# A change to a kernel

A Trainium2 kernel in raw Bass. Each change is traced through the code before it is run; then its result is given, and at the end why.

## The inputs

From the reference program:

~~~python
D_MODEL = 1024
BATCH = 1
SEQ = 128
DEPTH = 4
DEC_BATCH = 1
DEC_SEQ = 128
PAST_LEN = 128
GRID_W = 64
N_MIXERS = 3
N_DN = (DEPTH + 2) // 3
N_SC = (DEPTH + 1) // 3
N_NA = DEPTH // 3
N_DENSE = (DEPTH + 1) // 2
N_MOE = DEPTH // 2
DN_DK = 128
DN_DV = 128
DN_HEADS = D_MODEL // DN_DK
DN_CONV = 3
DN_CHUNK = 64
SC_CONV = 3
NA_HD = 64
NA_HEADS = D_MODEL // NA_HD
WIN_H = 8
WIN_W = 16
NA_QB = WIN_W
NA_KB = 2 * WIN_W
D_FF = 2816
N_EXPERTS = 8
TOP_K = 2
D_FF_EXPERT = 1408
EPS = 1e-6
NEG_INF = -1e30
kernel_name = "hybrid_diffusion_trunk_step"
~~~

The reference program's inputs, by name, type and shape:

~~~text
x_prompt: float32 [1, 128, 1024]
x_sample: float32 [1, 128, 1024]
state_dn: float32 [1, 2, 2, 8, 128, 128]
cache_na_k: float32 [1, 1, 16, 128, 64]
cache_na_v: float32 [1, 1, 16, 128, 64]
c: float32 [1, 1024]
c_ctx: float32 [1024]
ada_w: float32 [4, 1024, 6144]
ada_b: float32 [4, 6144]
norm_mix: float32 [4, 1024]
norm_ffn: float32 [4, 1024]
dn_w_in: float32 [2, 1024, 4096]
dn_w_ab: float32 [2, 1024, 32]
dn_conv: float32 [2, 3, 3072]
dn_a_log: float32 [2, 2, 8]
dn_dt_bias: float32 [2, 2, 8]
dn_norm: float32 [2, 128]
dn_w_out: float32 [2, 1024, 1024]
sc_w_in: float32 [1, 1024, 3072]
sc_conv: float32 [1, 3, 1024]
sc_w_out: float32 [1, 1024, 1024]
na_w_qkv: float32 [1, 1024, 3072]
na_q_norm: float32 [1, 64]
na_k_norm: float32 [1, 64]
na_rpb: float32 [1, 16, 15, 31]
na_w_out: float32 [1, 1024, 1024]
ff_w_gu: float32 [2, 1024, 5632]
ff_w_down: float32 [2, 2816, 1024]
moe_router: float32 [2, 1024, 8]
moe_w_gu: float32 [2, 8, 1024, 2816]
moe_w_down: float32 [2, 8, 1408, 1024]
~~~

## The kernel

This version passes the check below. Parts that the changes do not touch are left out, as marked.

~~~python
from contextlib import ExitStack
import numpy as np
import concourse.bass as bass
from concourse import mybir
ALU = mybir.AluOpType
ACT = mybir.ActivationFunctionType
AX = mybir.AxisListType
F32 = mybir.dt.float32
P = 128
DM = 1024
KC = DM // P
T = 128
# ... lines 13 to 24 left out
SCR = {"dn": 5, "na": 3}
LEV = 6
# ... lines 27 to 34 left out
assert len(ROUND_CAP) == COLS
CAND = 3 * NE
KIND = ["dn", "sc", "na", "dn"]
C_ID, C_ONE, C_TF, C_TB, C_BLK, C_NAM, C_IDC, C_LEV = 0, 128, 256, 384, 512, 640, 768, 832
C_RK = C_LEV + LEV * 2 * HB
# ... lines 40 to 42 left out
def shape_constants():
# ... lines 44 to 53 left out
    c[:, C_BLK:C_BLK + P] = (i // HD) == (j // HD)
    qc, kc = i % GRID_W, j % GRID_W
    start = np.clip(qc - WIN_W // 2, 0, GRID_W - WIN_W)
    c[:, C_NAM:C_NAM + P] = np.where((kc >= start) & (kc < start + WIN_W), 0.0, NEG)
    i, j = np.arange(P)[:, None] % HB, np.arange(HB)[None, :]
    c[:, C_IDC:C_IDC + HB] = i == j
    def below(i, j, b):
        return ((i // (2 * b)) == (j // (2 * b))) & ((i // b) % 2 == 1) & ((j // b) % 2 == 0)
    for l in range(LEV):
        m = [-1.0 * below(i, j, 1 << l), -1.0 * below(j, i, 1 << l)]
        for d in range(2):
            x = C_LEV + (2 * l + d) * HB
            c[:, x:x + HB] = m[1 - d if l == 0 else d]
    c[:, C_RK:C_RK + NE * NE] = (np.arange(NE)[:, None] > np.arange(NE)[None, :]).reshape(-1)
    return c
# ... lines 69 to 89 stand in the diff
        self.first, self.slot, self.before, self.arrived = [], [], [], []
        self.scratch, self.scratch_before, self.moe_slot, self.moe_before = {}, {}, {}, {}
        self.ada = {}
        holder, landed, ptr, held, k = [None] * SLOTS, [0] * SLOTS, 0, [], 0
        def add(n, dmas):
            nonlocal ptr
            for _ in range(n):
                while ptr in held:
                    ptr = (ptr + 1) % SLOTS
                landed[ptr] += 16 * dmas
                self.slot.append(ptr)
                self.before.append(holder[ptr])
                self.arrived.append(landed[ptr])
                holder[ptr] = ("unit", len(self.slot) - 1)
                ptr = (ptr + 1) % SLOTS
        for l in range(DEPTH):
            f = {"in": {}, "out": {}}
            if KIND[l] != "sc":
                n = SCR[KIND[l]]
# ... lines 109 to 112 left out
                self.scratch_before[l] = ("moe" if any(k == "moe" for k, _ in kinds) else
                                          max([m for _, m in kinds], default=None))
            for name, i in sequence(l):
                (self.ada if name == "ada" else f[name])[i] = len(self.slot)
                add(1, 1)
            if KIND[l] != "sc":
# ... lines 119 to 132 left out
DN_LAYERS = [l for l in range(DEPTH) if KIND[l] == "dn"]
def trunk(nc, a, outs):
    y_p, y_s, new_dn, new_k, new_v = outs
    with ExitStack() as ctx:
# ... lines 137 to 155 left out
        ps = ctx.enter_context(nc.psum_tensor("ps", [P, 8, 512], F32))
# ... lines 157 to 166 left out
        def wk(off, *dims):
            n = int(np.prod(dims))
            assert off + n <= 10240
# ... lines 170 to 175 left out
        def scratch(l, off, *dims):
            s0, n = PLAN.scratch[l], SCR[KIND[l]]
            v = ring[:, s0:s0 + n, :].rearrange("p s n -> p (s n)")[:, off:off + int(np.prod(dims))]
            assert off + int(np.prod(dims)) <= n * SLOT
# ... lines 180 to 217 left out
        piece = [wk(W4, 1024), wk(W4 + 1024, 1024), wk(0, 1024)]
# ... lines 219 to 234 left out
        p_pro, p_ss, p_gu, p_ab, p_at = (sem("p_" + n) for n in ("pro", "ss", "gu", "ab", "at"))
        d_ae, d_ar = sem("d_ae"), sem("d_ar")
        piece_in = [sem(f"piece_in{b}") for b in range(BUFS)]
        d_pan, p_as = sem("d_pan"), sem("p_as")
# ... lines 239 to 247 left out
        d_bias = sem("d_bias")
        d_gate, d_fin, d_nx = sem("d_gate"), sem("d_fin"), sem("d_nx")
        d_dec, d_qd, d_m, d_r0, d_v = (sem("d_" + n) for n in ("dec", "qd", "m", "r0", "v"))
        d_max, d_p, d_pt = (sem("d_" + n) for n in ("max", "p", "pt"))
        a_chain, a_pro, a_sq, a_rs, a_h, a_pj, a_sl, a_silu, a_l2sq, a_l2n, a_l2r, a_gate = (
            sem("a_" + n) for n in ("chain", "pro", "sq", "rs", "h", "pj", "sl", "silu", "l2sq", "l2n", "l2r", "gate"))
        a_dec, a_qe, a_ut, a_y, a_z, a_o = (sem("a_" + n) for n in ("dec", "qe", "ut", "y", "z", "o"))
        a_exp, a_pt, a_mix = (sem("a_" + n) for n in ("exp", "pt", "mix"))
        o_z, filled = sem("o_z"), sem("filled")
        moe_in = [sem(f"moe_in{x}") for x in range(SLOTS)]
        moe = {n: sem(f"m_{n}") for n in
             ("p_gu", "p_tr", "p_dn", "p_ga", "p_ht", "p_rt", "p_yt", "p_gd", "p_td",
              "a_silu", "a_at", "a_y", "a_xg", "a_ht", "a_lg", "a_lo", "a_sd", "a_td",
              "d_act", "d_y", "d_g", "d_xg", "d_ht", "d_sel", "d_np", "d_lg", "d_idx", "d_yt", "d_ad", "y_out", "o_but",
              "p_bt", "p_sc", "a_bt", "d_bk", "d_yr", "d_res",
# ... lines 263 to 272 stand in the diff
        VT0, KT0 = {0: 0, 2: 4, 3: 8}, {0: 0, 2: 2, 3: 4}
        MIX0 = {0: 0, 1: 4, 3: 8}
        SMALL = {0: 48, 1: 64, 3: 112}
        FFN0 = {0: 0, 2: 22}
        FB = [0, 1, 7]
        GU_FREE = {0: 1, 1: 2, 4: 3, 5: 4, 2: 5, 3: 6, 6: 5, 7: 6}
        DN_FREE = {8: 2, 9: 3, 10: 4}
        GATE, UP, GATE_D, UP_D = [0, 4, 6], [1, 5, 7], 2, 3
        PG, PU = [0, 2, 0], [1, 3, 1]
        D_PARTS = {1: [(0, 0, 0, 256), (1, 256, 0, 128)], 2: [(1, 0, 128, 128), (2, 128, 0, 256)]}
        D_AT = {(9, 0): (1, 0), (10, 0): (1, 1), (9, 1): (1, 2), (10, 1): (2, 0), (9, 2): (2, 1), (10, 2): (2, 2)}
        ROWS = [64, 64, 64, 64, 73, 24, 2, 73]
        def last_in(j):
            return 3 if j >= 3 else {0: 2, 1: 2, 2: 5}[j]
        def nth(hd, k, per):
            return 2 * per * (hd // 2) + 2 * k + hd % 2 + 1
        def head(l, j, p):
            h = 2 * j + p
            return h, 2 * (j % 2) + p, H * DN_LAYERS.index(l) + h, (2, 6)[j % 2] + p, 4 + p
# ... lines 292 to 314 left out
        def ROWS512(l, core=False):
            if KIND[l] == "na" and not core:
                return scratch(l, 4096, 512)
            return hT[:, 4:6, :].rearrange("p k n -> p (k n)") if core else scratch(l, 4608, 512)
        def CB(l, b): return scratch(l, 520 * b, 2, 2, 130)
        def CY(l, b): return scratch(l, 1040 + 512 * b, 2, NT)
        def SQ(l, b): return scratch(l, (7168 if KIND[l] == "na" else 2560) + 512 * b, 512)
        def RS(l, b): return scratch(l, (8192 if KIND[l] == "na" else 3584) + 512 * b, 512)
# ... lines 323 to 330 left out
        def _(sp):
# ... lines 332 to 361 left out
            def rows(i):
                n, k = PLAN.ada[i], i % ADA_K
                l, t = ORDER[i // ADA_K] // ADA_T, ORDER[i // ADA_K] % ADA_T
                slot_free(n)
                sp.dma_start(ring[:, PLAN.slot[n], 0:2048],
                             a["ada_w"][l, k * P:(k + 1) * P, 2048 * t:2048 * (t + 1)]) \
# ... lines 368 to 374 left out
            for l in range(DEPTH):
                f = PLAN.first[l]
                w_in, w_out = {"dn": (a["dn_w_in"][l // 3], a["dn_w_out"][l // 3]),
                               "sc": (a["sc_w_in"][0], a["sc_w_out"][0]),
                               "na": (a["na_w_qkv"][0], a["na_w_out"][0])}[KIND[l]]
                for name, i in sequence(l):
                    if (l, name, i) == (0, "in", 0):
                        sp.dma_start(cst[:, C_TF:NCONST], a["consts"][:, C_TF:NCONST]).then_inc(consts_in, 16)
                    if name == "ada":
                        rows(i)
                    elif name == "in":
                        c = 4 * (i % 3) + i // 3 if KIND[l] == "sc" else i
# ... lines 387 to 451 left out
        def _(po):
# ... lines 453 to 467 left out
            def dn_small(j):
                po.dma_start(wab[:], a["dn_w_ab"][j].rearrange("(k p) n -> p k n", p=P)).then_inc(small_in, 16)
                po.dma_start(arow[0:1, 0:16], a["dn_a_log"][j:j + 1].rearrange("o d h -> o (d h)")) \
                    .then_inc(small_in, 16)
                po.dma_start(arow[0:1, 16:32], a["dn_dt_bias"][j:j + 1].rearrange("o d h -> o (d h)")) \
                    .then_inc(small_in, 16)
            def dn_states(l):
                i, j = DN_LAYERS.index(l), l // 3
                if isinstance(PLAN.scratch_before[l], int):
                    po.wait_ge(unit_done, PLAN.scratch_before[l] + 1)
                for d in range(2):
                    po.dma_start(S0(l)[:, d], a["state_dn"][0, j, d].rearrange("h k v -> k h v")) \
                        .then_inc(s0_in, 16)
                for h in range(H):
                    po.wait_ge(a_o, H * i + h + 1)
# ... lines 483 to 499 stand in the diff
            def experts(l):
                i = l // 2
                def fetch(dst, x, landed):
                    for g in range(2):
                        po.indirect_dma_start(dst[:, g, :], None, y_rows,
                                              bass.IndirectOffsetOnAxis(ap=rows_at[:, g, x:x + 1], axis=0)) \
                            .then_inc(landed[g], 16)
                po.wait_ge(moe["y_out"], (i + 1) * NARROW * 64 + 64)
                po.tensor_tensor(tick[0:1, :], iota[0:1, 0:1], iota[0:1, 0:1], ALU.mult).then_inc(moe["o_but"], 1)
                po.wait_ge(moe["d_idx"], i + 1)
                po.wait_ge(moe["o_but"], i + 1)
                po.wait_ge(filled, 16 * RND)
                fetch(y_lo, 1, [moe["lo_in"]] * 2)
                fetch(y_hi, 0, [moe["hi_in0"], moe["hi_in1"]])
            po.wait_ge(unit_done, PLAN.first[0]["in"][0] + 1)
# ... lines 515 to 529 left out
            assert PLAN.scratch_before[2] == "moe"
# ... lines 531 to 556 left out
        def _(pe):
# ... lines 558 to 572 left out
            ada_next, ada_turned = [0], [0]
            def ada_turn(tr, buf):
                t = ada_turned[0]
                ada_turned[0] += 1
                pe.wait_ge(d_ae, t + 1)
                for c in range(4):
                    ins = pe.transpose(ps[:, tr, c * P:(c + 1) * P], buf[:, c * P:(c + 1) * P], ident)
                ins.then_inc(p_at, 1)
            def ada(acc, tr=None, buf=None):
                i = ada_next[0]
                ada_next[0] += 1
                n, k = PLAN.ada[i], i % ADA_K
                if k == 0 and tr is None:
                    pe.wait_ge(d_ae, i // ADA_K)
                elif k == 0 and ada_turned[0] < i // ADA_K:
                    ada_turn(tr, buf)
                arrive(n)
                for q in range(4):
                    ins = mm(ps[32 * q:32 * q + 2, acc, :], csil[:, :, k],
                             ring[:, PLAN.slot[n], 512 * q:512 * q + 512], k == 0, k == ADA_K - 1)
                ins.then_inc(unit_done, 1)
            def norm(s):
# ... lines 595 to 599 left out
                pe.wait_ge(d_ar, ada_turned[0])
                for _ in range(6):
# ... lines 602 to 615 left out
            def out_proj(l):
                def mixed(k):
                    if KIND[l] == "na":
# ... lines 619 to 621 left out
                pe.wait_ge(d_ar, ada_turned[0])
# ... lines 623 to 625 left out
                for ks in (range(6), range(6, KC)):
                    for c in range(2):
                        for k in ks:
                            if c == 0:
                                mixed(k)
# ... lines 631 to 642 left out
            def deltanet(l):
# ... lines 644 to 661 left out
                def gates_sums():
                    pe.wait_ge(d_gate, 3 * i + 2)
                    if l == 0:
                        pe.wait_ge(d_ar, ada_turned[0])
# ... lines 666 to 678 left out
                for w in range(16):
# ... lines 680 to 685 left out
                    if l == 0:
                        ada(7, 6, ROWS512(l))
# ... lines 688 to 700 left out
                if l == 0:
                    ada_turn(7, ROWS512(l))
                k_turned(0)
                k_turned(1)
                pe.wait_ge(d_ar, ada_turned[0])
# ... lines 706 to 722 left out
                def s_kk(h, w, hd, X, Y):
                    if h >= 2:
                        pe.wait_ge(a_ut, nth(hd - 2, LEV - 1, LEV))
# ... lines 726 to 730 left out
                def s_ks(j):
                    if j == 0 or l == 0:
                        pe.wait_ge(d_ar, ada_turned[0])
                    for h in (2 * j, 2 * j + 1):
                        for d in range(2):
                            ins = mm(cols(ZB, 2 * (h % 2) + d), kT[:, h, P:NT], S0(l)[:, d, h, :])
# ... lines 737 to 753 left out
                def s_w(lev):
                    def f(h, w, hd, X, Y):
                        pe.wait_ge(a_ut, nth(hd, lev - 1, LEV))
# ... lines 757 to 760 left out
                def s_ut(lev):
                    def f(h, w, hd, X, Y):
                        pe.wait_ge(d_m, nth(hd, lev - 1, LEV - 1))
                        last = lev == LEV - 1
# ... lines 765 to 773 left out
                def s_y(h, w, hd, X, Y):
                    pe.wait_ge(a_ut, nth(hd, LEV - 1, LEV))
                    pe.wait_ge(d_r0, hd + 1)
# ... lines 777 to 783 left out
                def s_z(j):
                    last = head(l, j, 1)[2] + 1
                    pe.wait_ge(d_r0, last + (2 if j + 1 < PAIRS else 0))
                    if l == 0:
                        pe.wait_ge(d_ar, ada_turned[0])
                    pe.wait_ge(a_y, last)
                    for p in range(2):
                        w = head(l, j, p)[1]
                        for c, src, dst in half:
                            ins = mm(ps[dst, ZB, (2 * p + c % 2) * P:(2 * p + c % 2 + 1) * P], AT(l, w)[src, c, dst],
                                     MM(l, w)[src, c, :])
                    ins.then_inc(p_z, 1)
                def s_tz(h, w, hd, X, Y):
                    pe.wait_ge(a_z, hd + 1)
                    for c, src, dst in half:
                        ins = mm(ps[dst, X, c * P:(c + 1) * P], UT(l, w)[dst, 1, c, :], TT(l, w)[dst, c, :], False,
                                 True, skip_group_check=True)
                    ins.then_inc(p_tz, 1)
                def s_o(h, w, hd, X, Y):
                    pe.wait_ge(d_v, hd + 1)
                    for g in range(2):
                        terms = [(MM(l, w)[:, 2 * d + g, :], QD(l, w)[:, 2 * d + g, :]) for d in range(2)]
                        if g == 1:
                            terms += [(S0(l)[:, d, h, :], QE(l, w)[:, d, :]) for d in range(2)]
                        for t, (x, y) in enumerate(terms):
                            mm(cols(X, g), x, y, t == 0, t == len(terms) - 1)
# ... lines 810 to 822 stand in the diff
                both(s_gc, 0)
                for j in range(PAIRS + 1):
                    new, old = j < PAIRS, j > 0
# ... lines 826 to 857 stand in the diff
                u = PLAN.first[l]["in"]
                for n in range(12):
                    j, part = n // 3, n % 3
                    if n >= 2:
                        m = n - 2
                        if m % 3 == 2:
                            pe.wait_ge(d_prod, m // 3 + 1)
                        else:
                            pe.wait_ge(a_pj, PJ0[l] + 2 * (m // 3) + m % 3 + 1)
                    project(u[n], n % 2, hT, 2 * l if n == 0 else None)
                pe.wait_ge(a_pj, PJ0[l] + 8)
            def attention(l):
                u = PLAN.first[l]["in"]
                def ctx_turned():
                    pe.wait_ge(ctx_in, 32)
                    pe.wait_ge(d_ar, ada_turned[0])
                    for m in range(2):
                        for c in range(4):
                            ins = pe.transpose(ps[:, 6 + m, c * P:(c + 1) * P],
                                               kctok[:, (4 * m + c) * P:(4 * m + c + 1) * P], ident)
                        ins.then_inc(p_ct, 1)
                def v_turned(n):
                    pe.wait_ge(a_pj, PJ0[l] + 9 + n)
                    if n >= 2:
                        pe.wait_ge(d_vt, VT0[l] + n - 1)
                    for c in range(4):
                        g, ch = c // 2, 2 * n + c % 2
                        ins = pe.transpose(ps[:, 4 + n % 2, c * P:(c + 1) * P],
                                           mixT[:, ch, g * P:(g + 1) * P], ident)
                    ins.then_inc(p_vt, 1)
                def k_turned(m):
                    pe.wait_ge(d_l2, L20[l] + 7 + m)
# ... lines 890 to 895 stand in the diff
                    project(u[w], w % 2, hT, 2 * l if w == 0 else None)
                    if 1 <= w <= 8:
                        sums(l, w - 1, 2 + (w - 1) % 2, blk64)
                    elif w == 9:
                        v_turned(0)
                    elif w == 10:
                        ctx_turned()
                        v_turned(1)
                        k_turned(0)
                    elif w == 11:
                        v_turned(2)
                        k_turned(1)
                v_turned(3)
                pe.wait_ge(d_ct, 2)
                pe.wait_ge(d_kt, KT0[l] + 2)
                pe.wait_ge(d_bias, 1)
                pe.wait_ge(d_ar, ada_turned[0])
# ... lines 913 to 922 left out
                def turned(j):
                    pe.wait_ge(d_p, j + 1)
                    if j >= 1:
                        pe.wait_ge(a_pt, j)
                        pe.wait_ge(d_pt, j)
                    for hh in range(2):
                        for t in range(3):
                            ins = pe.transpose(ps[:, 4 + hh, t * P:(t + 1) * P],
                                               SS(j % 2)[:, hh, t * P:(t + 1) * P], ident)
                    ins.then_inc(p_pt, 1)
                def values(j):
                    p = j % 2
                    pe.wait_ge(a_pt, j + 1)
                    pe.wait_ge(d_pt, j + 1)
                    if j >= 1:
                        pe.wait_ge(a_mix, j)
                    for hh in range(2):
                        r, h = slice(64 * hh, 64 * hh + 64), 2 * j + hh
                        c = slice(h * HD, (h + 1) * HD)
                        mm(ps[r, 6, P:NT], na_vtok[:, 1, c], PT(p)[:, hh, 0:P], True, False)
                        mm(ps[r, 6, P:NT], vctx[:, h, :], PT(p)[:, hh, P:2 * P], False, True)
                        ins = mm(ps[r, 6, 0:P], na_vtok[:, 0, c], PT(p)[:, hh, 2 * P:3 * P])
                    ins.then_inc(p_av, 1)
                def keep_warm(n):
                    for _ in range(n):
                        mm(ps[:, 7, 0:2 * P], ident, cst[:, C_ID:C_ID + 2 * P])
                for x in range(KC + 2):
                    if x >= 2:
# ... lines 951 to 957 stand in the diff
            def experts(l):
                s, i, q0 = 2 * l + 1, l // 2, done[0]
                mm(ps[:, 1, 0:P], ones, tri[0])
                pe.wait_ge(small_in, SMALL[l] + (16 if l == 3 else 0))
                for k in range(KC):
                    pe.wait_ge(d_h, 8 * s + k + 1)
                    pe.wait_ge(a_h, 8 * s + k + 1)
                    for g in range(2):
                        ins = mm(ps[:, 2, 8 * g:8 * g + 8], hT[:, k, g * P:(g + 1) * P], rout[:, k, :],
                                 k == 0 and g == 0, k == KC - 1, skip_group_check=True)
                ins.then_inc(moe["p_rt"], 1)
                for m in range(4):
                    for c in range(4):
                        g, k = m // 2, 4 * (m % 2) + c
                        ins = pe.transpose(ps[:, 4 + m, c * P:(c + 1) * P], hT[:, k, g * P:(g + 1) * P], ident)
# ... lines 973 to 994 left out
                def columns(q, s, j, j_d, bank):
# ... lines 996 to 999 left out
                    for k in range(KC):
# ... lines 1001 to 1003 left out
                        for n, (b, at, c, width) in enumerate(D_PARTS.get(s, ())):
# ... lines 1005 to 1013 left out
                def turn(q, s):
                    pe.wait_ge(moe["d_act"], q * 3 + (s + 1))
                    if s > 0:
                        pe.wait_ge(moe["a_at"], q * 3 + s)
                    rows = P if s else CAP
                    for c in range(3):
                        ins = pe.transpose(ps[:, 6, c * P:c * P + rows], ma_s[0:rows, s, c * P:(c + 1) * P],
                                           ident[0:rows, 0:rows])
                    ins.then_inc(moe["p_tr"], 1)
# ... lines 1023 to 1040 left out
                def columns_small(q, pieces, bank, done):
                    for j, _ in pieces:
# ... lines 1043 to 1196 left out
                def body(q, first, last=False):
                    gate_up(q, 0, first)
                    gate_up(q, 1, first)
                    turn(q, 0)
# ... lines 1201 to 1203 left out
                    turn(q, 1)
# ... lines 1205 to 1208 left out
                    turn(q, 2)
# ... lines 1210 to 1227 left out
            def ffn(l):
# ... lines 1229 to 1236 left out
                    for v in range(2):
                        for k in range(KC):
                            if first and j == 0 and v == 0:
                                pe.wait_ge(d_h, 8 * (2 * l + 1) + k + 1)
                                pe.wait_ge(a_h, 8 * (2 * l + 1) + k + 1)
                            ins = mm(ps[:, FB[j % 3], v * NT:(v + 1) * NT], w[:, v, k, :], hT[:, k, :],
                                     k == 0, k == KC - 1)
                    ins.then_inc(p_gu, 1)
                def down(it, j, start=False, stop=False):
                    pe.wait_ge(d_act, it * SLOTS + (c0 + j + 1))
                    w = ring[:, PLAN.slot[n0 + j], 2 * KC * P:SLOT]
                    for k in range(KC):
                        ins = mm(ps[:, 2 + k // 2, (k % 2) * NT:(k % 2 + 1) * NT], w[:, k * P:(k + 1) * P],
                                 act_s[:, j % 3, :], start and k % 2 == 0, stop, skip_group_check=True)
                        if stop and k in (1, 3, 5):
# ... lines 1252 to 1258 stand in the diff
                            ins = mm(ps[32 * q:32 * q + 2, 6, :], pick2[g], acc_ada[:, g, 512 * q:512 * q + 512],
                                     g == 0, g == 1)
# ... lines 1261 to 1272 stand in the diff
                if l == 0:
                    pe.wait_ge(a_pro, 1)
                    for _ in range(EARLY):
                        ada(0, 1, ROWS512(0))
                    pe.wait_ge(par_in, 16 * N_PAR)
                    for k, r in enumerate(ROWS):
                        ins = pe.transpose(ps[:, 4 + k // 4, (k % 4) * P:(k % 4) * P + r],
                                           prow[0:r, k, :], ident[0:r, 0:r])
                    ins.then_inc(p_pro, 1)
                    ada_turn(1, ROWS512(0))
                {"dn": deltanet, "sc": shortconv, "na": attention}[KIND[l]](l)
                out_proj(l)
                norm(2 * l + 1)
                (experts if l % 2 else ffn)(l)
            pe.wait_ge(d_x, 8 * DEPTH)
# ... lines 1288 to 1293 left out
        def _(act):
# ... lines 1295 to 1342 left out
            def deltanet(l):
# ... lines 1344 to 1380 left out
                def s_ut(lev):
                    def g(h, w, hd, X, Y):
                        act.wait_ge(p_ut, nth(hd, lev, LEV))
                        first = 256 if lev == LEV - 1 else 0
                        last = 256 if lev == 0 else 512
# ... lines 1386 to 1391 left out
                def s_z(h, w, hd, X, Y):
                    p = h % 2
                    act.wait_ge(p_z, hd // 2 + 1)
                    f(TT(l, w)[HB:P, 0:2, :], ps4(ZB)[HB:P, 2 * p:2 * p + 2, :], ACT.Copy, scale=-1.0)
                    f(TT(l, w)[0:HB, 2:4, :], ps4(ZB)[0:HB, 2 * p:2 * p + 2, :], ACT.Copy, scale=-1.0) \
# ... lines 1397 to 1403 left out
                def both(step, j):
                    for p in range(2):
                        step(*head(l, j, p))
                both(s_qe, 0)
                for j in range(PAIRS + 1):
# ... lines 1409 to 1411 left out
                    if j < PAIRS:
# ... lines 1413 to 1415 left out
                    for lev in range(1, LEV if j < PAIRS else 1):
                        if lev == LEV - 1 and j + 1 < PAIRS:
                            both(s_qe, j + 1)
                        both(s_ut(lev), j)
# ... lines 1420 to 1430 left out
            def attention(l):
# ... lines 1432 to 1461 left out
                def turned(j):
                    act.wait_ge(p_pt, j + 1)
                    f(PT(j % 2)[:, 0, :], ps[:, 4, 0:384], ACT.Copy).then_inc(a_pt, 1)
                def mixed(j):
                    act.wait_ge(p_av, j + 1)
                    f(mixT[:, j, :], ps[:, 6, 0:NT], ACT.Copy).then_inc(a_mix, 1)
                for x in range(KC + 2):
                    if x >= 2:
                        turned(x - 2)
                    if 1 <= x <= KC:
                        expo(x - 1)
                    if x >= 2:
                        mixed(x - 2)
            done = [0]
            def experts(l):
# ... lines 1477 to 1491 left out
                def turned(q, s, first):
                    act.wait_ge(moe["p_tr"], q * 3 + (s + 1))
                    if not first:
                        act.wait_ge(moe["p_dn"], q * 4)
                    if s == 0:
                        f(ma_T[:, s, :].rearrange("p (c n) -> p c n", c=3)[:, :, 0:CAP], ps4(6)[:, 0:3, 0:CAP], ACT.Copy) \
                            .then_inc(moe["a_at"], 1)
                    else:
                        f(ma_T[:, s, :], ps[:, 6, 0:GW], ACT.Copy).then_inc(moe["a_at"], 1)
# ... lines 1501 to 1539 left out
                def body(r, first, last=False):
# ... lines 1541 to 1547 left out
                    turned(q, 0, first)
                    gated(q, 2, first)
                    turned(q, 1, first)
                    if not last:
                        tokens(q + 1)
                    turned(q, 2, first)
# ... lines 1554 to 1613 left out
            for l in range(DEPTH):
                norm(2 * l)
                {"dn": deltanet, "sc": shortconv, "na": attention}[KIND[l]](l)
# ... lines 1617 to 1619 left out
        def _(dve):
# ... lines 1621 to 1641 left out
            ada_out, ada_in = [0], [0]
            def ada_rows(acc, buf):
                t = ada_out[0]
                ada_out[0] += 1
                dve.wait_ge(unit_done, PLAN.ada[ADA_K * (t + 1) - 1] + 1)
                cp(buf, ps[:, acc, :]).then_inc(d_ae, 1)
            def modulation(tr):
                i = ada_in[0]
                ada_in[0] += 1
                l, t = ORDER[i] // ADA_T, ORDER[i] % ADA_T
                dve.wait_ge(p_at, i + 1)
                new = mods[:, l, 16 * t:16 * t + 16, :].rearrange("p (q s) g -> p s q g", q=4)
                bias = par[:, l, 16 * t:16 * t + 16].rearrange("p (q s) -> p s q", q=4)[:, :, :, None]
                got = ps[:, tr, :].rearrange("p (s q r) -> p s q r", s=4, q=4)[:, :, :, 0:2]
                tt(new, got, bias.to_broadcast([P, 4, 4, 2]), ALU.add).then_inc(d_ar, 1)
                if t != 1:
                    m = t // 2
                    dve.wait_ge(d_ar, i + 1)
                    link(stt(gscs[:, l, m], mods[:, l, 24 * m + 8:24 * m + 16, :], 1.0,
                             par[:, l, 48 + 8 * m:56 + 8 * m, None].to_broadcast([P, KC, 2]), ALU.add, ALU.mult))
# ... lines 1662 to 1699 left out
            def deltanet(l):
# ... lines 1701 to 1716 left out
                for w in range(12):
# ... lines 1718 to 1726 left out
                    if l == 0 and w == 7:
                        ada_rows(7, ROWS512(l))
                    if l == 0 and w == 8:
                        modulation(6)
# ... lines 1731 to 1764 left out
                if l == 0:
                    ada_rows(7, ROWS512(l))
                    modulation(7)
# ... lines 1768 to 1788 left out
                def s_r0(h, w, hd, X, Y):
                    dve.wait_ge(p_ks, hd // 2 + 1)
                    for d in range(2):
                        x = (2 * (h % 2) + d) * P
                        ins = stt(R0(l, w)[:, d, :], ps[:, ZB, x:x + P], col(NEG_EG, d, 1, h),
                                  vtok[:, h, 1, :], ALU.mult, ALU.add)
                    ins.then_inc(d_r0, 1)
# ... lines 1796 to 1808 left out
                    tt(UT(l, w)[:, 1], MW(l, w), identc[:, None, :].to_broadcast([P, 4, HB]), ALU.add)
                    tt(four(QD(l, w)), ps4(Y)[:, None, 2:4, :].to_broadcast([P, 2, 2, P]), four(TT(l, w)),
                       ALU.mult).then_inc(d_qd, 1)
                    dve.wait_ge(a_qe, hd + 1)
                    tt(QE(l, w), QE(l, w), qT[:, h, None, P:NT].to_broadcast([P, 2, P]), ALU.mult)
                def s_m(lev):
                    def f(h, w, hd, X, Y):
                        dve.wait_ge(p_w, nth(hd, lev - 1, LEV - 1))
                        tt(four(MW(l, w)), ps[:, X, 0:4 * HB].rearrange("p (d g n) -> p d g n", d=2, g=2), level(lev),
                           ALU.mult).then_inc(d_m, 1)
                    return f
                def s_v(h, w, hd, X, Y):
                    dve.wait_ge(p_tz, hd + 1)
                    tt(VS(l, h % 2), ps4(X)[:, 0:4:2, :], every(BKD, 2, h), ALU.mult)
                    tt(MM(l, w), ps4(X), every(BETA, 4, h), ALU.mult).then_inc(d_v, 1)
# ... lines 1824 to 1835 stand in the diff
                        s_qd(*head(l, j, 0))
                        both(s_r0, j)
# ... lines 1838 to 1856 stand in the diff
                    ins = stt(t, t, par[:, 4 + l, 72:73], RS(l, m % 2), ALU.mult, ALU.mult)
                    ins.then_inc(d_l2, 1)
                    dve.wait_ge(d_l2, L20[l] + 8 + m + 1)
                    tt(t, t, pair(zT, m), ALU.mult).then_inc(d_mix, 1)
            def shortconv(l):
                u = PLAN.first[l]["in"]
                for b in range(2):
                    dve.memset(sc_cu[:, b, :, :, 0:1], 0.0)
                    ins = dve.memset(sc_cu[:, b, :, :, 129:130], 0.0)
                link(ins)
                for j in range(4):
                    b = j % 2
                    dve.wait_ge(a_pj, PJ0[l] + 2 * j + 2)
                    dve.wait_ge(unit_done, u[3 * j + 2] + 1)
                    tt(sc_cu[:, b].rearrange("p c g n -> p (c g) n")[:, :, 1:129],
# ... lines 1872 to 1878 left out
            def attention(l):
# ... lines 1880 to 1914 left out
                    dve.wait_ge(a_exp, j + 1)
                    su = sv(MX4, 32)[:, 8 * p + 4:8 * p + 8]
                    link(dve.reciprocal(su, su))
                    for hh in range(2):
                        for m, (x, y) in enumerate(((0, 2 * P), (2 * P, 3 * P))):
                            ins = ts(SS(p)[:, hh, x:y], SS(p)[:, hh, x:y], su[:, 2 * m + hh:2 * m + hh + 1], None,
                                     ALU.mult)
                    ins.then_inc(d_p, 1)
                def turned(j):
                    dve.wait_ge(p_pt, j + 1)
                    cp(PT(j % 2)[:, 1, :], ps[:, 5, 0:384]).then_inc(d_pt, 1)
                for x in range(KC + 2):
                    if x >= 2:
                        turned(x - 2)
                    if x < KC:
# ... lines 1930 to 1935 stand in the diff
                dve.wait_ge(moe["p_rt"], 3 * i + 1)
                lg, e = sv(LG, 2, NE), sv(CMB, 2, NE)
                link(cp(sv(LG, 16), ps[:, 2, 0:16]))
                shape = [P, 2, NE, NE]
                other = lg[:, :, None, :].to_broadcast(shape)
                own = lg[:, :, :, None].to_broadcast(shape)
                tt(rk[:, 0], other, own, ALU.is_gt)
                link(tt(rk[:, 1], other, own, ALU.is_equal))
                lower = cst[:, C_RK:C_RK + 64].rearrange("p (e f) -> p e f", e=NE)
                for g in range(2):
                    ins = tt(rk[:, 1, g], rk[:, 1, g], lower, ALU.mult)
                link(ins)
                link(tt(rk[:, 0], rk[:, 0], rk[:, 1], ALU.add))
                sel, mx = sv(SEL, 16), sv(MX, 4)
                dve.tensor_reduce(sel, rk[:, 0].rearrange("p g e f -> p (g e) f"), AX.X, ALU.add)
# ... lines 1951 to 2143 left out
                    body(r + 1, False)
                small(NARROW - 2)
                body(NARROW - 1, False, True)
                output(q0 + (NARROW - 1), NARROW * (i + 1) - 1)
                n_last = dve.value_load(rounds[0:1, 0:1], min_val=1, max_val=1 + EXTRA)
                with dve.Fori(0, n_last) as r:
                    wide(r + NARROW)
                done[0] = dve.snap(q0 + n_last + NARROW)
                dve.wait_ge(moe["d_res"], done[0] * 4 + (4 - 28 * (i + 1)))
                dve.memset(col_v[0:1, 0, 0:1], 0.0).then_inc(d_x, 4)
            def ffn(l):
                c0, revs = FFN0[l], DFF // DFE
                def unit(it, j, first):
                    dve.wait_ge(a_silu, it * SLOTS + (c0 + j + 1))
                    if not first or j >= 3:
# ... lines 2159 to 2171 stand in the diff
                            ins = ts(t, piece[b], c, None, ALU.mult)
                        else:
                            dve.wait_ge(d_pan, 2 * (base + n - 2) + g + 1)
                            ins = stt(t, piece[b], c, t, ALU.mult, ALU.add)
                        ins.then_inc(d_pan, 1)
# ... lines 2177 to 2188 stand in the diff
                    if b < 3:
                        dve.wait_ge(p_last, 3 * (l // 2) + b + 1)
                    else:
                        dve.wait_ge(unit_done, PLAN.first[l]["ffn"] + SLOTS * revs)
                    residual(l, b, 2 + b, 40)
            for l in range(DEPTH):
                if l == 0:
                    parameters()
                    ada_rows(0, ROWS512(0))
                    modulation(1)
                norm(2 * l)
                {"dn": deltanet, "sc": shortconv, "na": attention}[KIND[l]](l)
                out_proj(l)
                norm(2 * l + 1)
                (experts if l % 2 else ffn)(l)
# ... lines 2204 to 2206 left out
_INS = ["x_prompt", "x_sample", "state_dn", "cache_na_k", "cache_na_v", "c", "c_ctx", "ada_w", "ada_b",
# ... lines 2208 to 2224 left out
~~~

## The check

Each version is built for the chip and then run in the instruction-level simulator with its race detector on. The run must end, and the outputs must be finite and agree with the reference within bounds. A version can fail by a data race, a semaphore race, a deadlock, NaN or inf, wrong values, a read of memory that it has not written, or a refusal by the build. The simulator fills memory that was never written with NaN and refuses most reads of bytes that still belong to an earlier tile. The race detector takes semaphore waits and drains, with what follows from them, as order. Queue order serves between TensorE's matmuls and transposes, except in the row-tile case below; on another engine it does not order a compute instruction's write after an earlier compute instruction's read, whatever the distance. It also counts as data races, when nothing orders them, two engines on one PSUM bank and 32-partition quadrant, reads included; two matmuls from different row tiles of one tiling mode into one bank and quadrant; and two Pool instructions in which different Q7 cores both read or both write the same 16 partitions, the cores being counted from each operand's start partition. A wait on an engine's compute instruction covers its earlier compute instructions. Most reads of SBUF or PSUM bytes last written under another tensor's name are refused, padding included.

## Change 1, to the kernel above

~~~diff
--- before.py
+++ after.py
@@ -69,21 +69,27 @@
 N_IN = {"dn": 16, "sc": 12, "na": 12}
 ADA_K, ADA_T = KC, 3
 ADA_N = ADA_K * ADA_T
-EARLY, GATES, CORE = 8, 16, 24
-WARM = [0, 6] + [0] * 6 + [3, 5]
-ORDER = [0, 1, 2, 6, 7, 8, 3, 4, 5, 9, 10, 11]
-FFN_ADA = {0: (6, 7, 8), 2: (9, 10, 11)}
-PIECES = 2 * ADA_K * ADA_T
+EARLY, GATES, NA_CORE = 8, 16, 16
+ORDER = [0, 1, 2, 3, 4, 5, 6, 7, 8, 9, 10, 11]
+FFN_ADA = {0: (3, 4, 5, 6), 2: (9, 10, 11)}
+NA_ADA = 7
+PIECES = {l: 2 * ADA_K * len(x) for l, x in FFN_ADA.items()}
+PIECE0 = {0: 0, 2: PIECES[0]}
+SUMS0 = {0: 0, 2: len(FFN_ADA[0])}
 BUFS = 3
-SHARE = [3, 3, 3, 3, 2, 2, 0, 3, 3, 3, 3, 2, 2, 0, 4, 3, 3, 3, 3, 0, 0, 0]
-SUMS_AT, TURN_AT = {6: 0, 13: 1, 19: 2}, {7: 0, 14: 1, 20: 2}
-assert sum(SHARE) == PIECES
+SHARE = {0: [4, 4, 3, 3, 2, 2, 4, 4, 4, 2, 2, 4, 4, 4, 2, 2, 4, 4, 4, 2, 0, 0],
+         2: [3, 3, 3, 3, 2, 2, 0, 3, 3, 3, 3, 2, 2, 0, 4, 3, 3, 3, 3, 0, 0, 0]}
+SUMS_AT = {0: {5: 0, 10: 1, 15: 2, 20: 3}, 2: {6: 0, 13: 1, 19: 2}}
+TURN_AT = {0: (6, 11, 16, 21), 2: (7, 14, 20)}
+assert all(sum(SHARE[l]) == PIECES[l] for l in PIECES)
 def sequence(l):
-    ada = [("ada", x) for x in range(EARLY + GATES + CORE)]
+    ada = [("ada", x) for x in range(EARLY + GATES)]
     units = [("in", i) for i in range(N_IN[KIND[l]])]
     if l == 0:
         mixed = [u for pair in zip(units, ada[EARLY:EARLY + GATES]) for u in pair]
-        units = ada[:EARLY] + mixed + ada[EARLY + GATES:EARLY + GATES + CORE]
+        units = ada[:EARLY] + mixed
+    if KIND[l] == "na":
+        units = units + [("ada", ADA_K * NA_ADA + x) for x in range(NA_CORE)]
     return units + [("out", i) for i in range(4)]
 class Plan:
     def __init__(self):
@@ -263,10 +269,11 @@
               "lo_in", "hi_in0", "hi_in1")}
         ctx.enter_context(nc.allow_non_contiguous_dma("weight panels and small parameters"))
         PAIRS, ZB = H // 2, 1
-        PANELS = [{1: 5, 10: 1}] + [{3: 1, 4: 1, 5: 1, 9: 1, 12: 1, 15: 1}] * 3
-        TURN_UT1 = (1, 3)
-        OUT_QD, OUT_M3, OUT_M5 = (1,), (2,), (3,)
-        assert sum(sum(x.values()) for x in PANELS) == CORE
+        NA_ACC = 7
+        NA_PANELS = [1, 3, 2, 2, 0, 3, 3, 2, 0, 0]
+        NA_WARM = [0, 0, 0, 0, 0, 0, 0, 0, 0, 5]
+        NA_DONE, NA_TURN = (3, 7), (4, 8)
+        assert sum(NA_PANELS) == NA_CORE
         PJ0 = {0: 0, 1: 12, 2: 20, 3: 32}
         SL0 = {0: 0, 3: 12}
         L20 = {0: 0, 2: 12, 3: 20}
@@ -483,17 +490,17 @@
                     po.dma_start(new_dn[0, j, :, h].rearrange("d k v -> k d v"), STG(l, h % 2)) \
                         .then_inc(state_out[h % 2], 16)
             def ffn_panels(l):
-                base = PIECES * (l // 2)
+                base = PIECE0[l]
                 po.wait_ge(d_h, 8 * (2 * l + 2))
                 po.wait_ge(a_h, 8 * (2 * l + 2))
-                for n in range(PIECES):
+                for n in range(PIECES[l]):
                     x, k, h = n // (2 * ADA_K), n // 2 % ADA_K, n % 2
-                    third = ORDER[FFN_ADA[l][x]]
+                    third, b = ORDER[FFN_ADA[l][x]], (base + n) % BUFS
                     c = 2048 * (third % ADA_T) + 1024 * h
                     if n >= BUFS:
                         po.wait_ge(d_pan, 2 * (base + n - BUFS + 1))
-                    po.dma_start(piece[n % BUFS], a["ada_w"][third // ADA_T, k * P:(k + 1) * P, c:c + 1024]) \
-                        .then_inc(piece_in[n % BUFS], 16)
+                    po.dma_start(piece[b], a["ada_w"][third // ADA_T, k * P:(k + 1) * P, c:c + 1024]) \
+                        .then_inc(piece_in[b], 16)
             dn_small(0)
             po.memset(tick[0:1, :], 0.0).then_inc(moe["y_out"], 64)
             done = [0]
@@ -810,13 +817,6 @@
                     for d in range(2):
                         ins = mm(cols(X, 2 + d), ktok[:, h, :], VS(l, h % 2)[:, d, :])
                     ins.then_inc(p_o, 1)
-                def panels(j, x):
-                    for _ in range(PANELS[j].get(x, 0) if l == 0 and j < PAIRS else 0):
-                        ada(0)
-                def turn(j, when):
-                    if l == 0 and j in when:
-                        pe.wait_ge(d_r0, head(l, j, 1)[2] + 1)
-                        ada_turn(ZB, ROWS512(l, True))
                 def both(step, j):
                     for p in range(2):
                         step(*head(l, j, p))
@@ -826,32 +826,22 @@
                     if new:
                         both(s_kk, j)
                         s_ks(j)
-                        panels(j, 1)
                     if old:
                         both(s_y, j - 1)
                         s_z(j - 1)
                     if new:
                         s_t(*head(l, j, 0))
                     if old:
-                        panels(j, 3)
                         both(s_tz, j - 1)
-                        panels(j, 4)
                     if new:
                         s_t(*head(l, j, 1))
                     if old:
                         both(s_o, j - 1)
-                        panels(j, 5)
                     for lev in range(1, LEV if new else 1):
                         both(s_w(lev), j)
-                        panels(j, 5 + 2 * lev)
                         both(s_ut(lev), j)
-                        if lev == 1:
-                            turn(j, TURN_UT1)
-                        panels(j, 6 + 2 * lev)
                         if lev == LEV - 2 and j + 1 < PAIRS:
                             both(s_gc, j + 1)
-                if l == 0:
-                    ada_turn(ZB, ROWS512(l, True))
                 for m in range(4):
                     sums(l, 8 + m, 2 + m % 2, ones)
             def shortconv(l):
@@ -890,6 +880,7 @@
                     for c in range(4):
                         ins = pe.transpose(ps[:, 2 + m, c * P:(c + 1) * P], kT[:, 4 * m + c, 0:P], ident)
                     ins.then_inc(p_kt, 1)
+                ada_next[0] = ADA_K * NA_ADA
                 for w in range(12):
                     if w >= 2:
                         pe.wait_ge(a_pj, PJ0[l] + w - 1)
@@ -951,7 +942,13 @@
                         turned(x - 2)
                     if x < KC:
                         scores(x)
-                    keep_warm(WARM[x])
+                    for _ in range(NA_PANELS[x]):
+                        ada(NA_ACC, NA_ACC, ROWS512(l, True))
+                    if x in NA_TURN:
+                        ada_turn(NA_ACC, ROWS512(l, True))
+                    if NA_WARM[x]:
+                        pe.wait_ge(d_ar, ada_turned[0])
+                        keep_warm(NA_WARM[x])
                     if x >= 2:
                         values(x - 2)
             done = [0]
@@ -1252,7 +1249,7 @@
                             ins.then_inc(p_last, 1)
                     return ins.then_inc(unit_done, 1)
                 def ada_sums(x):
-                    pe.wait_ge(d_pan, 2 * (PIECES * (l // 2) + 2 * ADA_K * (x + 1)))
+                    pe.wait_ge(d_pan, 2 * (PIECE0[l] + 2 * ADA_K * (x + 1)))
                     pe.wait_ge(d_ar, ada_turned[0])
                     for g in range(2):
                         for q in range(4):
@@ -1261,12 +1258,12 @@
                     ins.then_inc(p_as, 1)
                 for n in range(SLOTS * revs):
                     gate_up(n // SLOTS, n % SLOTS, n < SLOTS)
-                    if n in TURN_AT:
+                    if n in TURN_AT[l]:
                         ada_turn(6, rows_ffn)
                     if n > 0:
                         down((n - 1) // SLOTS, (n - 1) % SLOTS, start=n == 1)
-                    if n in SUMS_AT:
-                        ada_sums(SUMS_AT[n])
+                    if n in SUMS_AT[l]:
+                        ada_sums(SUMS_AT[l][n])
                 down(revs - 1, SLOTS - 1, stop=True)
             for l in range(DEPTH):
                 norm(2 * l)
@@ -1824,12 +1821,6 @@
                 def both(step, j):
                     for p in range(2):
                         step(*head(l, j, p))
-                def out(j, when):
-                    if l == 0 and j in when:
-                        ada_rows(0, ROWS512(l, True))
-                def turned(j, when):
-                    if l == 0 and j in when:
-                        modulation(ZB)
                 both(s_dec, 0)
                 for j in range(PAIRS + 1):
                     if j < PAIRS:
@@ -1838,19 +1829,10 @@
                         s_qd(*head(l, j, 1))
                     if j > 0:
                         both(s_v, j - 1)
-                    out(j, OUT_QD)
                     for lev in range(1, LEV if j < PAIRS else 1):
-                        if lev == 2:
-                            turned(j, TURN_UT1)
                         if lev == LEV - 1 and j + 1 < PAIRS:
                             both(s_dec, j + 1)
                         both(s_m(lev), j)
-                        if lev == 3:
-                            out(j, OUT_M3)
-                        if lev == LEV - 1:
-                            out(j, OUT_M5)
-                if l == 0:
-                    modulation(ZB)
                 for m in range(4):
                     dve.wait_ge(a_l2r, L20[l] + 8 + m + 1)
                     t = pair(mixT, m)
@@ -1930,6 +1912,10 @@
                         highest(x)
                     if 1 <= x <= KC:
                         weigh(x - 1)
+                    if x in NA_DONE:
+                        ada_rows(NA_ACC, ROWS512(l, True))
+                    if x in NA_TURN:
+                        modulation(NA_ACC)
             done = [0]
             def routing(l):
                 i = l // 2
@@ -2159,13 +2145,13 @@
                         dve.wait_ge(unit_done, it * SLOTS + (PLAN.first[l]["ffn"] + j - last_in(j) + 1))
                     tt(act_s[:, j % 3, :], gate_s[:, j % 3, :], ps[:, FB[j % 3], NT:2 * NT], ALU.mult) \
                         .then_inc(d_act, 1)
-                base = PIECES * (l // 2)
+                base = PIECE0[l]
                 def weigh(n):
                     x, k, h = n // (2 * ADA_K), n // 2 % ADA_K, n % 2
-                    b, lm = n % BUFS, n // BUFS + PIECES // BUFS * (l // 2)
-                    dve.wait_ge(piece_in[b], 16 * (lm + 1))
+                    b = (base + n) % BUFS
+                    dve.wait_ge(piece_in[b], 16 * ((base + n) // BUFS + 1))
                     if k == 0 and h == 0 and x > 0:
-                        dve.wait_ge(p_as, ADA_T * (l // 2) + x)
+                        dve.wait_ge(p_as, SUMS0[l] + x)
                     for g in range(2):
                         t, c = acc_ada[:, g, 1024 * h:1024 * h + 1024], csil[:, g, k:k + 1]
                         if k == 0:
@@ -2177,12 +2163,13 @@
                 piece_n = 0
                 for n in range(SLOTS * revs):
                     unit(n // SLOTS, n % SLOTS, n < SLOTS)
-                    if n in SUMS_AT:
-                        dve.wait_ge(p_as, ADA_T * (l // 2) + SUMS_AT[n] + 1)
+                    if n in SUMS_AT[l]:
+                        ada_out[0] += 1
+                        dve.wait_ge(p_as, SUMS0[l] + SUMS_AT[l][n] + 1)
                         cp(rows_ffn, ps[:, 6, :]).then_inc(d_ae, 1)
-                    if n in TURN_AT:
+                    if n in TURN_AT[l]:
                         modulation(6)
-                    for _ in range(SHARE[n]):
+                    for _ in range(SHARE[l][n]):
                         weigh(piece_n)
                         piece_n += 1
                 for b in range(4):
~~~

### Trace

**Step 1. Hunks in order.**
- Header: `ORDER` becomes identity, `CORE` and `WARM` go, `NA_CORE = 16` and `NA_ADA = 7` appear. `FFN_ADA`, `PIECES`, `SHARE`, `SUMS_AT` and `TURN_AT` become per-layer tables.
- `sequence`: layer 0 loses 24 ada units; the "na" layer gains units 56..71 between "in" and "out".
- Constants: `PANELS`, `TURN_UT1` and `OUT_*` are replaced by `NA_ACC = 7`, `NA_PANELS`, `NA_WARM`, `NA_DONE`, `NA_TURN`.
- Pool `ffn_panels`: base `PIECE0[l]`, buffer `(base + n) % BUFS`, semaphores `piece_in` and `d_pan`.
- PE deltanet: panels and turns removed (banks 0 and ZB).
- PE attention: `ada_next[0]` is set to 56; `ada`, `ada_turn` and a `d_ar` wait are added, all on bank 7, with rows in `hT[:, 4:6]`.
- PE ffn: tables per layer, `d_pan` base.
- DVE deltanet: `out` and `turned` removed. DVE attention: `ada_rows(7)` and `modulation(7)` added. DVE ffn: bases, plus `ada_out[0] += 1`.

**Step 2. Turn numbering.** Layer 0 makes turns 0, 1 and 2 (24 units). FFN 0 makes 3, 4, 5, 6. NA makes 7 and 8, and FFN 2 makes 9, 10, 11. `modulation` takes `ORDER[i]` with i counting 0..11, so the thirds match. `ada_out` reaches 3 in layer 0 and 7 after FFN 0. In attention `ada_rows` then waits for `PLAN.ada[63] + 1` and later `PLAN.ada[71] + 1`, and both keys exist through `ADA_K * NA_ADA + x`. `rows(56)` takes third 7, so layer 2, t = 1, as intended.

**Step 3. FFN 0 shares.** The running sum of `SHARE[0]` is 16 after n = 4, 32 after n = 9, 48 after n = 14 and 64 after n = 19. The sums at n = 5, 10, 15, 20 therefore find `d_pan` at 32, 64, 96, 128, exactly what `ada_sums` asks. The total 64 equals `2 * 8 * 4`. DVE waits on `p_as` before the first piece of the next third. The turn at n = 21 is still inside 22 trips. No cycle appears: `ada_turn` waits on `d_ae` from trip n - 1, and `modulation(6)` follows `unit(n)`.

**Step 4. Do piece buffers stay aligned in layer 2?** Base 64 gives b = 1 and count 64 // 3 + 1 = 22. Layer 0 loaded buffer 1 for n = 1, 4, ..., 61, which is 21 loads, so the first load of layer 2 is number 22. Buffer 0 had 22 loads, and index 66 asks for 23. Pool and DVE use the same formula. `SUMS0[2]` is 4, the number of sums in layer 0. Counts agree.

**Step 5. Removed deltanet waits.** The removed `pe.wait_ge(d_r0, ...)` and `d_ae` waits guarded only the removed panels and turns. `s_ks` and `s_z` still wait on `d_ar` at `ada_turned` = 3, which `ada_turn(7, ...)` with `modulation(7)` before the core supplies. Nothing else leaned on the removed waits in the printed lines.

**Step 6. Attention, first third.** `NA_PANELS` runs 1, 3, 2, 2, so units 56..63 are issued at x = 0..3. Is bank 7 free at x = 0? `ctx_turned` used bank 7, and `pe.wait_ge(d_ct, 2)` plus `pe.wait_ge(d_ar, ada_turned[0])` stand before the loop. At i = 56, `ada_turned[0] < 7` is false since it is 7, so no extra turn is made. DVE copies bank 7 at x = 3 after unit 63. PE at x = 4 calls `ada_turn`, whose `d_ae >= 8` orders the transposes into bank 7 after that copy.
The row buffer `hT[:, 4:6]` is written after `weigh(2)`, whose `a_exp` wait depends on scores issued after the last projection. That write is ordered.

**Step 7. Attention, second third.** After the turn at x = 4, DVE runs `modulation(7)` at the end of its x = 4: it waits `p_at >= 8` and reads `ps[:, 7, :]`, then increments `d_ar` to 8. PE at x = 5 issues unit 64 through `ada(NA_ACC, NA_ACC, ...)`, with k = 0, so it starts writing bank 7 on partitions 32q and 32q + 1 of all four quadrants.

Which wait makes unit 64 follow that read? In `ada`, `if k == 0 and tr is None` is false because `tr` is 7. The branch `elif k == 0 and ada_turned[0] < i // ADA_K` tests 8 < 8, false. Only `arrive(n)` remains, and it concerns the weight transfer. No `d_ar` wait is made here; the added one stands under `if NA_WARM[x]`, which is nonzero only at x = 9.

**Step 8. Could another wait at x = 5 cover it?** PE `turned(3)` waits `d_p >= 4`, `a_pt >= 3`, `d_pt >= 3`. DVE gives `d_p` = 4 in `weigh(3)` and `d_pt` = 3 in `turned(2)`, both at x = 4 but before `modulation(7)`. A wait covers earlier instructions of that engine, not the next one. `scores(5)` lies in lines left out. The only printed DVE increments after this modulation that PE could receive there are `d_ar` = 8 and `d_pt` = 4 from DVE `turned(3)`; `highest(5)` and `weigh(4)` come later still. Score operands and banks have no printed link to either. The DMA slot reuse waits on `unit_done`, which is PE progress.

Earlier use differed: layer 0 calls `ada(7, 6, ...)`, accumulating in 7 and turning in 6, so the `d_ae` wait sufficed. With both in bank 7 it does not.

**Step 9. Consequence.** A TensorE write and a VectorE read on bank 7, the same quadrants, have nothing ordering them. The Trainium skill's PSUM page says any two engines on one bank and quadrant at once collide, and the hardware does not arbitrate. PE's x = 5 needs only `weigh(3)`, and modulation starts just after it.

**Step 10. Remaining places.** The turn at x = 8 waits `d_ae >= 9`; the x = 9 warm matmuls wait `d_ar >= 9`. `out_proj` also waits on `d_ar`. DVE at x = 3 and x = 7 waits on PE panels of the same trip, which PE issues without needing later DVE work, so no hang.

**Step 11. Weighing.** Numbering, piece counts and slots close. The unordered reuse of bank 7 by unit 64 after `modulation(7)` is the single fault found, and it exists on every schedule unless an unseen line of `scores` waits past it. The forecast is a data race on PSUM bank 7 in the attention layer.

Verdict before the run: it fails with a data race (chance of passing: 10 in 100).

### Result

The version failed with a data race.

~~~text
PsumBankConflict: PSUM bank conflict (core 0): PE WRITE(ps) and the earlier DVE READ(ps) both use PSUM bank 7, partitions 0-31, and nothing orders them: the earlier instruction is DVE instruction #857 and engine PE is only synchronized with DVE instructions through #856.
Prior Instruction I-16540 : DVE TensorTensor wait:S[p_at]>=8 out=[dt.float32@mods_set+224:[[384, 128], [2, 4], [8, 4], [1, 2]]] in=[dt.float32@ps_set+3584:[[4096, 128], [32, 16], [1, 2]], dt.float32@par_set+272:[[1024, 128], [1, 4], [4, 4], [0, 2]]] op=AluOpType.add  update:S[d_ar]++1
Current Instruction I-7319 :  PE Matmult wait:S[slot_in8]>=288 out=[dt.float32@ps_set+3584:[[4096, 2], [1, 512]]] in=[dt.float32@ring_set+24576:[[33792, 128], [1, 512]], dt.float32@csil_set:[[16, 128], [8, 2]]] start_tensor_calc=True stop_tensor_calc=False tile_size=(128, 32) tile_position=(0, 0) 
~~~

## Trying a fix

Step 7 found it. The earlier DVE READ is `modulation(NA_ACC)` at x = 4 (waits `p_at` >= 8, increments `d_ar`). The PE WRITE, with only `slot_in8` on it, is unit 64 at x = 5. PE needs `d_ar` >= 8 before it; a wait ahead of the panels supplies that.

~~~diff
--- before.py
+++ after.py
@@ -943,4 +943,5 @@
                     if x < KC:
                         scores(x)
+                    pe.wait_ge(d_ar, ada_turned[0])
                     for _ in range(NA_PANELS[x]):
                         ada(NA_ACC, NA_ACC, ROWS512(l, True))
~~~

At x = 0 to 4 the wait asks for 7, already met before the loop; at x = 5 to 8 it asks for 8, which DVE gives at the end of its x = 4 from `p_at` 8, raised by PE at x = 4. At x = 9 it asks for 9. No printed DVE step before those increments needs later PE work, so a cycle is unlikely. The remaining risk is a fault hidden behind this one in left-out lines. Chance of passing: 82 in 100.

The patched version passed the check.

The pass confirms that unit 64 lacked only the `d_ar` wait; the patched version was not run on a chip. The patch cures the fault. It gives up the overlap of unit 64 with `modulation(NA_ACC)`; at the other trips the wait asks for nothing new, and at x = 9 it makes the one under `if NA_WARM[x]` redundant. The trip's wait could also stand in `ada`, for calls where `acc` equals `tr`.

## Why change 1 failed

The deciding rule, on the Trainium skill's PSUM page, is that TensorE and VectorE must not use one bank and quadrant at once. Before the change, `ada(7, 6, ...)` kept accumulator and turn in separate banks, as did `ada(0)` with its turns in `ZB`, so waiting for the copy-out through `d_ae` was enough. That page has colliding reads return wrong data, so on a chip the modulation values could come out wrong wherever the two accesses meet in time.

The trace in hindsight. The forecast was right, with the true cause. Step 1 has a slip that decides nothing: `FFN_ADA` was already a table per layer, and only its entries changed. Step 7 decided it. Step 8 tested the other waits, and the message settles its open doubt about the left-out lines of `scores(5)`. The recount agrees with steps 3, 4 and 6: units 56 to 63 fall at x = 0 to 3, `SHARE[0]` reaches 16, 32, 48 and 64, and buffer 1 takes 21 loads in layer 0. Step 6 rested partly on left-out lines, for the emptying of bank 7 behind `d_ct` and for `a_exp`. The patched version's pass supports the bookkeeping of steps 2 to 5.

To carry over. When a change makes one PSUM bank serve as both accumulator and transpose target, check that the next group's first matmul is ordered after the last read of the transposed data, since a wait on the earlier copy-out no longer covers it.
